# A change to a kernel

A Trainium2 kernel in raw Bass. Each change is traced through the code before it is run; then its result is given, and at the end why.

## The inputs

From the reference program:

~~~python
D_MODEL = 1024
BATCH = 1
SEQ = 1024
DEPTH = 1
N_META = 16
HEAD_DIM = 64
CONF_HEADS = 8
SC_HEADS = 8
CONF_W = CONF_HEADS * HEAD_DIM
SC_W = SC_HEADS * HEAD_DIM
MIX_W = CONF_W + SC_W
PROJ_W = 2 * CONF_W + 3 * SC_W
CONF_KERNEL = 31
SC_KERNEL = 3
N_GROUPS = 4
EXPERTS_PER_GROUP = 8
N_EXPERTS = N_GROUPS * EXPERTS_PER_GROUP
TOP_K_EXPERT = 2
D_EXPERT = 512
MOE_BLOCK = 256
EPS = 1e-6
kernel_name = "hymba_conformer_shortconv_hier_moe"
_drawn_inputs = setup_inputs
def setup_inputs(seed: int = 0) -> dict:
    key = jax.random.key(seed)
    ks = jax.random.split(key, 20)
    f32 = jnp.float32
    nrm = lambda k, shape, scale: jax.random.normal(k, shape, f32) * scale
    return {
        "x": nrm(ks[0], (BATCH, SEQ, D_MODEL), 1.0),
        "meta_tokens": nrm(ks[1], (N_META, D_MODEL), 1.0),
        "norm_mix_g": 1.0 + nrm(ks[2], (DEPTH, D_MODEL), 0.02),
        "w_in": nrm(ks[3], (DEPTH, D_MODEL, PROJ_W), D_MODEL ** -0.5),
        "conf_dw_w": nrm(ks[4], (DEPTH, CONF_KERNEL, CONF_W), CONF_KERNEL ** -0.5),
        "conf_dw_b": nrm(ks[5], (DEPTH, CONF_W), 0.02),
        "conf_ln_g": 1.0 + nrm(ks[6], (DEPTH, CONF_W), 0.02),
        "conf_ln_b": nrm(ks[7], (DEPTH, CONF_W), 0.02),
        "sc_conv_w": nrm(ks[8], (DEPTH, SC_KERNEL, SC_W), SC_KERNEL ** -0.5),
        "w_out": nrm(ks[9], (DEPTH, MIX_W, D_MODEL), MIX_W ** -0.5),
        "norm_ffn_g": 1.0 + nrm(ks[10], (DEPTH, D_MODEL), 0.02),
        "w_router_group": nrm(ks[11], (DEPTH, D_MODEL, N_GROUPS), D_MODEL ** -0.5),
        "b_router_group": nrm(ks[12], (DEPTH, N_GROUPS), 0.01),
        "w_router_expert": nrm(ks[13], (DEPTH, D_MODEL, N_EXPERTS), D_MODEL ** -0.5),
        "b_router_expert": nrm(ks[14], (DEPTH, N_EXPERTS), 0.01),
        "w_exp_gate": nrm(ks[15], (DEPTH, N_EXPERTS, D_MODEL, D_EXPERT), D_MODEL ** -0.5),
        "w_exp_up": nrm(ks[16], (DEPTH, N_EXPERTS, D_MODEL, D_EXPERT), D_MODEL ** -0.5),
        "w_exp_down": nrm(ks[17], (DEPTH, N_EXPERTS, D_EXPERT, D_MODEL), D_EXPERT ** -0.5),
        "final_norm_g": 1.0 + nrm(ks[18], (D_MODEL,), 0.02),
    }
def setup_inputs(seed=0):
    import zlib
    import numpy as np
    out = dict(_drawn_inputs(seed))
    spreads = {}
    factors = {'conf_ln_g': 3.148,
     'conf_ln_b': 3.46,
     'norm_ffn_g': 2.668,
     'b_router_group': 5.206,
     'b_router_expert': 5.513,
     'final_norm_g': 2.913}
    for name, (base, spread) in spreads.items():
        noise = np.random.default_rng([zlib.crc32(name.encode()), seed]).standard_normal(out[name].shape)
        drawn = base * np.exp(spread * noise) if base else spread * noise
        out[name] = __import__('jax').numpy.asarray(drawn.astype(out[name].dtype))
    for name, factor in factors.items():
        out[name] = (out[name] * factor).astype(out[name].dtype)
    return out
~~~

## The kernel

This version passes the check below. Parts that the changes do not touch are left out, as marked.

~~~python
import concourse.bass as bass
from concourse import mybir
from concourse.alu_op_type import AluOpType as ALU
ACT = mybir.ActivationFunctionType
AX = mybir.AxisListType
F32 = mybir.dt.float32
F32R = mybir.dt.float32r
I32 = mybir.dt.int32
U32 = mybir.dt.uint32
P = 128
D = 1024
KD = D // P
META = 16
SEQ = 1024
NT = SEQ // P
TG = META + SEQ
CW = 512
NJ = CW // P
TAPS, STAPS = 31, 3
# ... lines 20 to 23 left out
NCH = TAPS + 3 + STAPS
CB, LG, LB, SW = TAPS, TAPS + 1, TAPS + 2, TAPS + 3
NG, NEG = 4, 8
NE = NG * NEG
NL = NG + NE
F = 512
# ... lines 30 to 36 stand in the diff
    def __init__(self, eng, sem):
        self.eng, self.sem, self.n, self.term = eng, sem, 0, None
    def value(self):
        return self.n if self.term is None else self.term + self.n
    def step(self, ins):
        ins.then_inc(self.sem, 1)
        self.n += 1
        self.eng.wait_ge(self.sem, self.value())
# ... lines 45 to 47 left out
    def end(self, trips):
        assert self.n - self.saved == self.per, (self.n - self.saved, self.per)
        self.n = self.saved + self.per * trips
        self.term = None
def trunk(nc, x, meta, w_in, chan, g_mix, w_out, g_ffn, w_rt, b_rt, w_gate, w_up, w_down, g_fin, out):
    hn_rows = nc.dram_tensor("hn_rows", (SEQ, D), F32).ap()
    y_rows = nc.dram_tensor("y_rows", (2 * SEQ, D), F32).ap()
    R1, R2, R3, R4, ST, SM = 0, 66560, 107520, 140288, 157056, 206208
    base0 = (nc.sbuf_base + 31) // 32 * 32
    def at(name, shape, dt, offset):
        return nc.alloc_sbuf_tensor_at(name, shape, dt, offset=base0 + offset)
# ... lines 59 to 73 left out
    mix = at("mix", [P, KD, SEQ], F32, R3)
    r = Bump(R3, R4)
    x_in = r("x_in", [P, 2, D])
    x_sc = r("x_sc", [P, 2, D])
    g_mix_b = r("g_mix_b", [P, D])
    r = Bump(R4, ST)
    a_buf = r("a_buf", [P, PAD + TG])
    cv = r("cv", [P, TG])
# ... lines 82 to 96 stand in the diff
    r = Bump(R4, ST)
    tri = r("tri", [P, P])
    ones = r("ones", [P, P])
# ... lines 100 to 105 left out
    asg_id = r("asg_id", [P, 2, NT])
    a1 = r("a1", [P, NT, NG, NEG])
    a2 = r("a2", [P, NT, NG, NEG])
    a12 = r("a12", [P, NT, NE])
    before = r("before", [P, NT + 1, NE])
    pos = r("pos", [P, NT, NE])
# ... lines 112 to 121 stand in the diff
    g_key = r("g_key", [P, NT, NG])
    sel = r("sel", [P, NT, NEG])
    sel2 = r("sel2", [P, NT, NEG])
    key = r("key", [P, NT, NEG])
    o1 = r("o1", [P, NT, NEG])
# ... lines 127 to 132 stand in the diff
    ro_i = r("ro_i", [P, 2, NT], I32)
    sl_f = r("sl_f", [P, 2, NT])
    ro_f = r("ro_f", [P, 2, NT])
    nblk = r("nblk", [P, NE])
# ... lines 137 to 144 left out
    gu_hi = at("gu_hi", [P, GUC, D], F32R, R1)
    gu_lo = at("gu_lo", [P, GUC, D], F32R, R1 + GUC * D * 4)
# ... lines 147 to 153 left out
    x_g = r("x_g", [P, D])
    y_sb = r("y_sb", [P, D])
    hid = r("hid", [P, F])
# ... lines 157 to 166 stand in the diff
    ones_cw = r("ones_cw", [P, P])
    chan_sb = r("chan_sb", [P, NJ * NCH])
    logit = r("logit", [P, NT, NL])
    w_rt_sb = r("w_rt_sb", [P, KD, NL])
    b_rt_b = r("b_rt_b", [P, NL])
    stat = r("stat", [P, 3, 32])
    eps = r("eps", [P, 1])
    gidx = r("gidx", [P, SLOTS], I32)
    sidx = r("sidx", [P, SLOTS], I32)
    wgt = r("wgt", [P, SLOTS])
    gidx_cur = r("gidx_cur", [P, 1], I32)
    sidx_cur = r("sidx_cur", [P, 1], I32)
    slot_tab = r("slot_tab", [1, 3 * SLOTS + 1], I32)
    ps = nc.alloc_psum_tensor("ps", [P, 8, 512], F32)
# ... lines 181 to 184 left out
    g3_in = sem("g3_in")
    x_full = [sem(f"x_full{i}") for i in range(2)]
    wi_full = [sem(f"wi_full{i}") for i in range(ROLES)]
    wo_full = [sem(f"wo_full{i}") for i in range(KD)]
    xr_full = [sem(f"xr_full{i}") for i in range(2)]
    hn_out = [sem(f"hn_out{i}") for i in range(2)]
    st_full = [sem(f"st_full{i}") for i in range(GUC + DNC)]
# ... lines 192 to 195 left out
    dve_own = sem("dve_own")
# ... lines 197 to 207 left out
    ev_dve = sem("ev_dve")
    conv_done = sem("conv_done")
    mean_done = sem("mean_done")
    cent_done = sem("cent_done")
    sq_done = sem("sq_done")
    var_done = sem("var_done")
    std_done = sem("std_done")
    nrm_done = sem("nrm_done")
    silu_done = sem("silu_done")
# ... lines 217 to 221 left out
    h_done = sem("h_done")
    hroot = sem("hroot")
    hn_done = sem("hn_done")
    hturned = sem("hturned")
    hnt_done = sem("hnt_done")
    rt_done = sem("rt_done")
    lg_done = sem("lg_done")
# ... lines 229 to 232 left out
    inv_in = sem("inv_in")
    inv_out = sem("inv_out")
# ... lines 235 to 237 left out
    gu_h = sem("gu_h")
    gu_l = sem("gu_l")
    dn_h = sem("dn_h")
    dn_l = sem("dn_l")
    gu_used = sem("gu_used")
    dn_used = sem("dn_used")
    idx_ok = sem("idx_ok")
# ... lines 245 to 248 left out
    xt_l = sem("xt_l")
# ... lines 250 to 253 left out
    ht_l = sem("ht_l")
    y_ev = sem("y_ev")
    y_out = sem("y_out")
    ys_full = [sem(f"ys_full{i}") for i in range(NT)]
    z_done = sem("z_done")
    froot = sem("froot")
    o_done = sem("o_done")
    o_out = [sem(f"o_out{i}") for i in range(2)]
    WO_SLOT = [5, 6, 7, 8, 9, 10, 11, 0]
# ... lines 263 to 268 stand in the diff
    block = block_cm.__enter__()
    @block.sync
    def _(sp):
# ... lines 272 to 274 left out
        sp.dma_start(g_mix_b[:], g_mix.partition_broadcast(P)).then_inc(param_in[0], 16)
        for q in (GL, UU):
            sp.dma_start(stage[:, q, :], w_in[q]).then_inc(wi_full[q], 16)
        sp.dma_start(chan_sb[:], chan).then_inc(param_in[1], 16)
        with sp.Fori(0, 3) as i:
            for half in range(2):
                sp.wait_ge(scaled, 2 * i + half + 1)
                sp.dma_start(x_in[:, half, :], x[bass.ds((2 * i + half + 1) * P, P), :]).then_inc(x_full[half], 16)
        sp.wait_ge(scaled, 7)
        sp.dma_start(x_in[:, 0, :], x[7 * P:8 * P, :]).then_inc(x_full[0], 16)
        for q in (CC, VV, BB):
            sp.dma_start(stage[:, q, :], w_in[q]).then_inc(wi_full[q], 16)
        for k in range(KD - 1):
            sp.dma_start(stage[:, WO_SLOT[k], :], w_out[k * P:(k + 1) * P, :]).then_inc(wo_full[k], 16)
        sp.dma_start(w_rt_sb[:], w_rt.rearrange("(k p) n -> p k n", p=P)).then_inc(param_in[2], 16)
        sp.dma_start(b_rt_b[:], b_rt.partition_broadcast(P)).then_inc(param_in[3], 16)
        with sp.Fori(0, NJ - 1) as j:
            for q in range(ROLES):
                sp.wait_ge(wi_l, ROLES * j + q + 1)
                sp.dma_start(stage[:, q, :], w_in[bass.ds(ROLES * j + ROLES + q, 1)].rearrange("a p n -> (a p) n")).then_inc(wi_full[q], 16)
        sp.wait_ge(wi_l, ROLES * NJ)
        sp.dma_start(stage[:, WO_SLOT[7], :], w_out[7 * P:8 * P, :]).then_inc(wo_full[7], 16)
        sp.wait_ge(proj, NJ * ROLES * 3)
        sp.dma_start(g_ffn_b[:], g_ffn.partition_broadcast(P)).then_inc(g2_in, 16)
        for t in range(2):
            sp.dma_start(x_res[:, t, :], x[t * P:(t + 1) * P, :]).then_inc(xr_full[t], 16)
        def load_expert(e, first, n, waits):
            for c in range(first, first + n):
                if waits is not None:
# ... lines 304 to 313 left out
                sp.dma_start(stage[:, c, :], ap).then_inc(st_full[c], 16)
        sp.wait_ge(wo_l, KD)
        load_expert(0, 0, GUC + DNC, None)
        with sp.Fori(0, 3) as i:
            for par in range(2):
                sp.wait_ge(hn_done, 2 * i + par + 1)
                sp.dma_start(hn_rows[bass.ds((2 * i + par) * P, P), :], hn[:, par, :]).then_inc(hn_out[par], 16)
                sp.dma_start(x_res[:, par, :], x[bass.ds((2 * i + par + 2) * P, P), :]).then_inc(xr_full[par], 16)
        for t in (6, 7):
            sp.wait_ge(hn_done, t + 1)
            sp.dma_start(hn_rows[t * P:(t + 1) * P, :], hn[:, t % 2, :]).then_inc(hn_out[t % 2], 16)
        load_expert(1, 0, GUC, (gu_l, 0))
        with sp.Fori(0, NE - 2) as e:
            load_expert(e + 2, 0, GUC, (gu_l, e * GUC + GUC))
# ... lines 328 to 343 stand in the diff
    def _(pool):
        own = Tally(pool, pool_own)
        nc.gpsimd.memset(x_in[:, 0, :], 0.0).then_inc(meta_zero, 1)
        own.step(nc.gpsimd.memset(ident[:], 0.0))
        nc.gpsimd.affine_select(out=ident[:], in_=ident[:], compare_op=ALU.not_equal, fill=1.0, base=0,
                                pattern=[[-1, P]], channel_multiplier=1).then_inc(consts, 1)
        nc.gpsimd.memset(ones_cw[:], 1.0 / CW).then_inc(consts, 1)
        for k in range(KD):
# ... lines 352 to 358 stand in the diff
                                pattern=[[1, P]], channel_multiplier=-1).then_inc(rconsts, 1)
        for ap, pattern, base, cm in (
                (iota_r[:], [[1, P]], 0, 0), (iota_s[:], [[1, SLOTS]], 0, 0), (part[:], [[0, 1]], 0, 1),
                (part1[:], [[0, 1]], 1, 1), (rev[:], [[-1, NEG]], NEG, 0), (thr[:], [[P, 7], [0, NE]], P, 0),
# ... lines 363 to 373 stand in the diff
        def gather(g, copies):
            if not isinstance(g, int) or g:
                pool.wait_ge(xt_done, g)
            nc.gpsimd.tensor_copy(gidx_cur[:], column(gidx, g)).then_inc(idx_ok, 1)
            pool.wait_ge(idx_ok, copies)
            nc.gpsimd.indirect_dma_start(out=x_g[:], out_offset=None, in_=hn_rows,
# ... lines 380 to 386 stand in the diff
            nc.gpsimd.indirect_dma_start(out=y_rows,
# ... lines 388 to 400 stand in the diff
        act.wait_ge(eps_ok, 1)
        def mean_root(src, junk_out, column, done):
            ssq = stat[:, 0, bass.ds(column, 1)] if not isinstance(column, int) else stat[:, 0, column:column + 1]
            rt = stat[:, 1, bass.ds(column, 1)] if not isinstance(column, int) else stat[:, 1, column:column + 1]
            own.step(nc.scalar.activation(junk_out, src, ACT.Square, accum_out=ssq))
            nc.scalar.activation(rt, ssq, ACT.Sqrt, bias=eps[:], scale=1.0 / D).then_inc(done, 1)
        def a0_root(n, half):
            if not isinstance(n, int) or n >= 2:
                act.wait_ge(turned, n - 1)
            act.wait_ge(x_full[half], 16 * ((n + (2 - half)) // 2) if isinstance(n, int) else n)
# ... lines 411 to 418 left out
        def wi_split(q, full):
            act.wait_ge(wi_full[q], full)
            nc.scalar.copy(wi_hi[:, q, :], stage[:, q, :]).then_inc(wi_h, 1)
# ... lines 422 to 442 left out
        def body_a(j, split_next):
            for b, (t0, n) in enumerate(BLK):
                act.wait_ge(proj, 15 * j + b + 1)
                nc.scalar.activation(sig[:, t0:t0 + n], ps[:, b, 0:n], ACT.Sigmoid).then_inc(ev_act, 1)
# ... lines 447 to 450 left out
            for b, (t0, n) in enumerate(BLK):
                act.wait_ge(proj, 15 * j + 6 + b + 1)
                nc.scalar.copy(c_sb[:, t0:t0 + n], ps[:, b, 0:n]).then_inc(ev_act, 1)
# ... lines 454 to 459 left out
        with act.Fori(0, NJ - 1) as j:
            body_a(j, True)
        body_a(NJ - 1, False)
        act.wait_ge(proj, NJ * 15)
# ... lines 464 to 529 stand in the diff
        act.wait_ge(exp_in, 2)
        nc.scalar.activation(vec[:, 5, :], vec[:, 4, :], ACT.Exp).then_inc(exp_out, 1)
        def gu_split(e1, c, used):
            if used is not None:
                act.wait_ge(gu_used, used + c + 1)
            act.wait_ge(st_full[c], e1 * 16 + 16)
            nc.scalar.copy(gu_hi[:, c, :], stage[:, c, :]).then_inc(gu_h, 1)
        def xt_copy(count):
            act.wait_ge(xt_done, count)
            for b in range(2):
                ins = nc.scalar.copy(xt_hi[:, 4 * b:4 * b + 4, :], ps[:, 4 + b, :].rearrange("p (k c) -> p k c", c=P))
# ... lines 541 to 551 stand in the diff
            ins.then_inc(y_ev, 1)
        act.wait_ge(op_done, NT)
# ... lines 554 to 560 stand in the diff
            beg = act.value_load(slot_tab[0:1, bass.ds(g + SLOTS, 1)], min_val=0, max_val=1) if not first_step else 1
            end = act.value_load(slot_tab[0:1, bass.ds(g + 2 * SLOTS, 1)] if not first_step else
                                 slot_tab[0:1, 2 * SLOTS:2 * SLOTS + 1], min_val=0, max_val=1)
            with act.If(end > 0):
# ... lines 565 to 568 left out
            with act.Else():
                if not first_step:
                    ht_copy(s)
                else:
                    act.wait_ge(gu_used, 1)
            act.wait_ge(gu_used, g * GUC + GUC)
            nc.scalar.activation(sil[:], ps[:, 0, :], ACT.Silu).then_inc(sil_done, 1)
            xt_copy(g + 2)
            def dn_split():
                for c in range(DNC):
                    if not first_step:
                        act.wait_ge(dn_used, s * DNC + c + 1)
                    act.wait_ge(st_full[GUC + c], e * 16 + 16)
                    nc.scalar.copy(dn_hi[:, c, :], stage[:, GUC + c, :]).then_inc(dn_h, 1)
            if first_step:
                dn_split()
# ... lines 585 to 601 stand in the diff
    def _(dve):
        own = Tally(dve, dve_own)
        v = nc.vector
        v.memset(eps[:], EPS).then_inc(eps_ok, 1)
        v.memset(a_buf[:, 0:PAD], 0.0).then_inc(ev_dve, 3)
        def a0_scale(n, half):
# ... lines 608 to 610 left out
            v.scalar_tensor_tensor(out=x_sc[:, half, :], in0=x_in[:, half, :], scalar=col(2), in1=g_mix_b[:],
                                   op0=ALU.mult, op1=ALU.mult).then_inc(scaled, 1)
# ... lines 613 to 622 left out
        def wi_low(q, count):
            dve.wait_ge(wi_h, count)
            v.tensor_tensor(wi_lo[:, q, :], stage[:, q, :], wi_hi[:, q, :].bitcast(F32), ALU.subtract).then_inc(wi_l, 1)
# ... lines 626 to 643 left out
        def body_a(j, split_next):
# ... lines 645 to 650 left out
            def taps(lo, hi):
                y = line(0)
                for k in range(lo, hi):
# ... lines 654 to 658 left out
                    if k == TAPS - 1:
                        ins.then_inc(conv_done, 1)
                        dve.wait_ge(conv_done, j + 1)
# ... lines 662 to 667 left out
            for b, (t0, n) in enumerate(BLK):
                dve.wait_ge(ev_act, 6 * j + b + 1)
                dve.wait_ge(proj, 15 * j + 3 + b + 1)
                v.tensor_tensor(a_buf[:, PAD + t0:PAD + t0 + n], ps[:, 3 + b, 0:n], sig[:, t0:t0 + n],
                                ALU.mult).then_inc(ev_dve, 1)
            low(UU)
            dve.wait_ge(ev_dve, 9 * j + 6)
# ... lines 675 to 677 left out
            for b, (t0, n) in enumerate(BLK):
                dve.wait_ge(ev_act, 6 * j + 3 + b + 1)
                dve.wait_ge(proj, 15 * j + 9 + b + 1)
                v.tensor_tensor(cv[:, t0:t0 + n], ps[:, 3 + b, 0:n], c_sb[:, t0:t0 + n], ALU.mult).then_inc(ev_dve, 1)
            low(VV)
            dve.wait_ge(ev_dve, 9 * j + 9)
# ... lines 684 to 691 left out
            for b, (t0, n) in enumerate(BLK):
# ... lines 693 to 699 left out
                v.tensor_tensor(seg, ps[:, b, skip:n], seg, ALU.mult).then_inc(ev_dve, 1)
            low(BB)
            taps(13, TAPS)
        with dve.Fori(0, NJ - 1) as j:
            own.loop(j, TAPS - 1 + STAPS)
# ... lines 705 to 725 stand in the diff
        def h_rows(t, par, full):
            dve.wait_ge(xr_full[par], full)
            dve.wait_ge(op_done, t + 1)
            hs = rows(t)
            for b in range(2):
# ... lines 731 to 764 stand in the diff
        lg_g = logit[:, :, 0:NG]
        lg_e = logit[:, :, NG:NL].rearrange("p t (g e) -> p t g e", g=NG)
        def spread(ap, n):
            return ap.unsqueeze(2).broadcast_to([P, ap.shape[1], n])
# ... lines 769 to 772 left out
        v.tensor_tensor(g_sh[:], lg_g, spread(m_g, NG), ALU.subtract).then_inc(exp_in, 1)
# ... lines 774 to 784 left out
        step(v.scalar_tensor_tensor(out=sel2[:], in0=o1[:], scalar=-3.0e38, in1=sel[:], op0=ALU.mult, op1=ALU.add))
        step(v.tensor_reduce(m_2, sel2[:], AX.X, ALU.max))
        v.tensor_tensor(diff, m_2, m_1, ALU.subtract).then_inc(exp_in, 1)
# ... lines 788 to 791 left out
        v.tensor_tensor(a12[:], flat1, flat2, ALU.add).then_inc(a_ready, 1)
        dve.wait_ge(exp_out, 2)
        step(v.tensor_reduce(g_sum, g_ex[:], AX.X, ALU.add))
        step(v.reciprocal(g_top, g_sum))
        step(v.tensor_scalar(den, q_e, 1.0, None, ALU.add))
# ... lines 797 to 802 stand in the diff
        for t in range(NT):
            step(v.tensor_tensor(before[:, t + 1, :], tot[:, t, :], before[:, t, :], ALU.add))
        step(v.tensor_tensor(pos[:], ps[:, 7, 0:256].rearrange("p (t e) -> p t e", e=NE), before[:, 0:NT, :], ALU.add))
# ... lines 806 to 814 left out
        v.tensor_scalar(slot_tab[0:1, 3 * SLOTS:3 * SLOTS + 1], s_end[0:1, NE - 1:NE], -1.0, None, ALU.add).then_inc(tab_in, 1)
        step(v.scalar_tensor_tensor(out=dest[:], in0=over_tiles(s_beg[:]), scalar=float(P), in1=pos[:],
                                    op0=ALU.mult, op1=ALU.add))
# ... lines 818 to 822 left out
        step(v.tensor_scalar(ro_i[:], dd_i[:], P - 1, None, ALU.bitwise_and))
        step(v.tensor_copy(sl_f[:], sl_i[:]))
# ... lines 825 to 836 stand in the diff
        step(v.tensor_copy(v_f[:], v_i[:]))
        step(v.tensor_tensor(gidx[:], v_f[:], inv[:], ALU.add))
        step(v.tensor_tensor(sidx[:], vm[:], inv[:], ALU.add))
        dve.wait_ge(tab_out, 1)
        v.tensor_copy(slot_tab[0:1, 0:3 * SLOTS].rearrange("p (k s) -> p k s", s=SLOTS),
                      ps[0:1, 5, 0:3 * P].rearrange("p (k s) -> p k s", s=P)[:, :, 0:SLOTS]).then_inc(tables, 1)
        def gu_low(e1, c):
            dve.wait_ge(gu_h, e1 * GUC + c + 1)
            v.tensor_tensor(gu_lo[:, c, :], stage[:, c, :], gu_hi[:, c, :].bitcast(F32), ALU.subtract).then_inc(gu_l, 1)
        def xt_low(count):
            dve.wait_ge(xt_h, count)
            for b in range(2):
                ins = v.tensor_tensor(xt_lo[:, 4 * b:4 * b + 4, :], split8(ps[:, 4 + b, :]),
                                      xt_hi[:, 4 * b:4 * b + 4, :].bitcast(F32), ALU.subtract)
            ins.then_inc(xt_l, 1)
# ... lines 852 to 861 stand in the diff
            beg = dve.value_load(slot_tab[0:1, bass.ds(g + SLOTS, 1)], min_val=0, max_val=1) if not first_step else 1
            end = dve.value_load(slot_tab[0:1, bass.ds(g + 2 * SLOTS, 1)] if not first_step else
                                 slot_tab[0:1, 2 * SLOTS:2 * SLOTS + 1], min_val=0, max_val=1)
            with dve.If(end > 0):
# ... lines 866 to 869 left out
            with dve.Else():
                if not first_step:
                    ht_low(s)
                else:
                    dve.wait_ge(gu_used, 1)
            dve.wait_ge(sil_done, g + 1)
            v.tensor_tensor(hid[:], ps[:, 1, :], sil[:], ALU.mult).then_inc(hid_done, 1)
            xt_low(g + 2)
            def dn_low():
                for c in range(DNC):
                    dve.wait_ge(dn_h, e * DNC + c + 1)
                    v.tensor_tensor(dn_lo[:, c, :], stage[:, GUC + c, :], dn_hi[:, c, :].bitcast(F32),
                                    ALU.subtract).then_inc(dn_l, 1)
            if first_step:
                dn_low()
            else:
                with dve.If(beg > 0):
                    dn_low()
# ... lines 888 to 914 stand in the diff
    def _(pe):
        mm = nc.tensor.matmul
        def three(o, s_hi, s_lo, m_hi_, m_lo_, start, stop):
            mm(o, s_hi, m_hi_, start=start, stop=False)
# ... lines 919 to 926 left out
        def a0_turn(n, half):
# ... lines 928 to 930 left out
            turn(x_sc[:, half, :], 2 * half, False).then_inc(turned, 1)
# ... lines 932 to 938 left out
        with pe.Fori(0, NJ) as j:
            for q in range(ROLES):
                pe.wait_ge(wi_l, ROLES * j + q + 1)
                for b, (t0, n) in enumerate(BLK):
                    if q == GL:
                        pe.wait_ge(ev_dve, 9 * j + b + 1)
                    elif q == CC:
                        pe.wait_ge(ev_act, 6 * j + b + 1)
                    elif q == VV:
                        pe.wait_ge(ev_dve, 9 * j + 3 + b + 1)
                    elif q == BB:
                        pe.wait_ge(ev_act, 6 * j + 3 + b + 1)
                    for k in range(KD):
# ... lines 952 to 967 stand in the diff
            if not isinstance(t, int) or t >= 2:
                pe.wait_ge(h_done, t - 1)
            for b in range(2):
                for k in range(KD):
                    ins = three(ps[:, 2 * par + b, :], m_hi[:, par, k, :], m_lo[:, par, k, :],
                                wo_hi[:, k, 512 * b:512 * b + 512], wo_lo[:, k, 512 * b:512 * b + 512], k == 0, k == KD - 1)
            ins.then_inc(op_done, 1)
        def turn_h(t, par):
            pe.wait_ge(hn_done, t + 1)
# ... lines 977 to 988 stand in the diff
        out_proj(0, 0)
        out_proj(1, 1)
        turn_h(0, 0)
# ... lines 992 to 1002 stand in the diff
        mm(ps[:, 7, 0:256], tri[:], a_all, start=True, stop=True)
        mm(ps[:, 7, 256:512], ones[:], a_all, start=True, stop=True).then_inc(ranks, 1)
        pe.wait_ge(tab_in, 1)
# ... lines 1006 to 1014 stand in the diff
            pe.wait_ge(gathered, count * 16)
# ... lines 1016 to 1022 stand in the diff
        def gate_up(g, e, middle):
            pe.wait_ge(xt_l, g + 1)
            if middle is not None:
                pe.wait_ge(hid_done, middle + 1)
            for c in range(GUC):
                pe.wait_ge(gu_l, e * GUC + c + 1)
                for kk in range(2):
                    k = 2 * (c // 2) + kk
                    cols = slice(512 * kk, 512 * kk + 512)
                    ins = three(ps[:, c % 2, :], xt_hi[:, k, :], xt_lo[:, k, :], gu_hi[:, c, cols], gu_lo[:, c, cols],
                                k == 0, k == KD - 1)
                ins.then_inc(gu_used, 1)
                if c == 3 and middle is not None:
# ... lines 1036 to 1042 stand in the diff
                    cols = slice(512 * n, 512 * n + 512)
                    ins = three(ps[:, 2 + n, :], ht_hi[:, c, :], ht_lo[:, c, :], dn_hi[:, c, cols], dn_lo[:, c, cols],
# ... lines 1045 to 1056 stand in the diff
                gate_up(s + 1, e, s)
                pe.wait_ge(xt_l, s + 2)
                turn_x(s + 3)
# ... lines 1060 to 1091 left out
~~~

## The check

Each version is built for the chip and then run in the instruction-level simulator with its race detector on. The run must end, and the outputs must be finite and agree with the reference within bounds. A version can fail by a data race, a semaphore race, a deadlock, NaN or inf, wrong values, a read of memory that it has not written, or a refusal by the build. The simulator fills memory that was never written with NaN and refuses most reads of bytes that still belong to an earlier tile.

## Change 1, to the kernel above

~~~diff
--- before.py
+++ after.py
@@ -30,7 +30,8 @@
 KF = F // P
 GUC, DNC = 8, 4
 MAXB = 2 * SEQ // P
-SLOTS = 48
+MAX_LAST = NE + MAXB - 2
+SLOTS = MAX_LAST + 4
 EPS = 1e-6
 OOB = 4096
 class Tally:
@@ -82,15 +83,15 @@
     sig = r("sig", [P, TG])
     c_sb = r("c_sb", [P, TG])
     r = Bump(R4, ST)
-    sq = r("sq", [P, NJ, 512])
-    std = r("std", [P, 512])
-    rstd = r("rstd", [P, 512])
+    sq = r("sq", [P, 2, NJ, 512])
     wo_hi = at("wo_hi", [P, KD, D], F32R, R1)
     wo_lo = at("wo_lo", [P, KD, D], F32R, R1 + KD * D * 4)
     r = Bump(R2, R3)
     m_hi = r("m_hi", [P, 2, KD, P], F32R)
     m_lo = r("m_lo", [P, 2, KD, P], F32R)
     x_res = r("x_res", [P, 2, D])
+    std = at("std", [P, 2, 512], F32, r.o)
+    rstd = at("rstd", [P, 2, 512], F32, r.o + 4096)
     hn = r("hn", [P, 2, D])
     hn_t = r("hn_t", [P, KD, P])
     g_ffn_b = r("g_ffn_b", [P, D])
@@ -112,10 +113,11 @@
     dest = r("dest", [P, NT, NE])
     prod = r("prod", [P, NT, NE])
     more = r("more", [P, 7, NE])
+    b_sq = r("b_sq", [P, D])
     r = Bump(R2, R3)
-    one_r = r("one_r", [P, 2 * NT, P])
+    one_r = r("one_r", [P, 2 * NT, P], F32R)
     one_s = r("one_s", [P, 2 * NT, SLOTS])
-    val_s = r("val_s", [P, 2 * NT, 2, SLOTS])
+    val_s = r("val_s", [P, 2 * NT, 3, SLOTS], F32R)
     g_sh = r("g_sh", [P, NT, NG])
     g_ex = r("g_ex", [P, NT, NG])
     g_one = r("g_one", [P, NT, NG])
@@ -127,6 +129,9 @@
     o2 = r("o2", [P, NT, NEG])
     vec = r("vec", [P, 12, NT])
     wk = r("wk", [P, 2, NT])
+    wk_hi = r("wk_hi", [P, 2, NT], F32R)
+    wk_lo = r("wk_lo", [P, 2, NT], F32R)
+    w_inv = r("w_inv", [P, SLOTS])
     dd = r("dd", [P, 2, NT])
     dd_i = r("dd_i", [P, 2, NT], I32)
     sl_i = r("sl_i", [P, 2, NT], I32)
@@ -157,10 +162,8 @@
     sil = r("sil", [P, F])
     r = Bump(R1, R3)
     ys = r("ys", [P, NT, 2, D])
-    g_fin_b = r("g_fin_b", [P, D])
-    z = r("z", [P, 2, D])
-    o_sb = r("o_sb", [P, 2, D])
     f_sq = r("f_sq", [P, D])
+    g_fin_b = at("g_fin_b", [P, D], F32, R2 + 2 * DNC * D * 4)
     stage = at("stage", [P, GUC + DNC, D], F32, ST)
     r = Bump(SM, SM + 6624)
     ident = r("ident", [P, P])
@@ -263,6 +266,8 @@
     A0C, BC, FC = 0, 9, 17
     def rows(t):
         return mix[:, :, bass.ds(t * P, P)] if not isinstance(t, int) else mix[:, :, t * P:(t + 1) * P]
+    def half(h):
+        return slice(512 * h, 512 * h + 512)
     def split8(ap):
         return ap.rearrange("p (k c) -> p k c", c=P)
     block_cm = nc.Block()
@@ -328,16 +333,17 @@
             load_expert(e + 1, GUC, DNC, (dn_l, e * DNC))
         load_expert(NE - 1, GUC, DNC, (dn_l, DNC * (NE - 2)))
         sp.wait_ge(tables, 1)
-        last = sp.value_load(slot_tab[0:1, 3 * SLOTS:3 * SLOTS + 1], min_val=NE - 1, max_val=SLOTS - 2)
+        last = sp.value_load(slot_tab[0:1, 3 * SLOTS:3 * SLOTS + 1], min_val=NE - 1, max_val=MAX_LAST)
+        sp.wait_ge(xt_l, last + 2)
+        sp.wait_ge(gu_used, last * GUC + GUC)
+        sp.dma_start(g_fin_b[:], g_fin.partition_broadcast(P)).then_inc(g3_in, 16)
         sp.wait_ge(y_out, last * 16 + 16)
         for t in range(NT):
             for k in range(2):
                 sp.dma_start(ys[:, t, k, :], y_rows[k * SEQ + t * P:k * SEQ + (t + 1) * P, :]).then_inc(ys_full[t], 16)
-            if t == 0:
-                sp.dma_start(g_fin_b[:], g_fin.partition_broadcast(P)).then_inc(g3_in, 16)
         for t in range(NT):
             sp.wait_ge(o_done, t + 1)
-            sp.dma_start(out[t * P:(t + 1) * P, :], o_sb[:, t % 2, :]).then_inc(o_out[t % 2], 16)
+            sp.dma_start(out[t * P:(t + 1) * P, :], ys[:, t, 1, :]).then_inc(o_out[t % 2], 16)
         for h in range(2):
             sp.wait_ge(o_out[h], 16 * NT // 2)
     @block.gpsimd
@@ -352,7 +358,7 @@
             pool.wait_ge(wo_h, k + 1)
             nc.gpsimd.tensor_tensor(wo_lo[:, k, :], stage[:, WO_SLOT[k], :], wo_hi[:, k, :].bitcast(F32),
                                     ALU.subtract).then_inc(wo_l, 1)
-        pool.wait_ge(silu_done, 2)
+        pool.wait_ge(var_done, 2)
         nc.gpsimd.memset(ones[:], 1.0).then_inc(rconsts, 1)
         own.step(nc.gpsimd.memset(tri[:], 1.0))
         nc.gpsimd.affine_select(out=tri[:], in_=tri[:], compare_op=ALU.is_gt, fill=0.0, base=0,
@@ -363,11 +369,14 @@
                 (asg_id[:], [[SEQ, 2], [P, NT]], 1, 1)):
             nc.gpsimd.iota(ap, pattern=pattern, base=base, channel_multiplier=cm,
                            allow_small_or_imprecise_dtypes=True).then_inc(rconsts, 1)
+        for c in range(GUC):
+            pool.wait_ge(gu_h, c + 1)
+            nc.gpsimd.tensor_tensor(gu_lo[:, c, :], stage[:, c, :], gu_hi[:, c, :].bitcast(F32), ALU.subtract).then_inc(gu_l, 1)
         pool.wait_ge(tables, 1)
         for h in range(2):
             pool.wait_ge(hn_out[h], 16 * NT // 2)
         nc.gpsimd.memset(x_g[:], 0.0).then_inc(xg_zero, 1)
-        last = pool.value_load(slot_tab[0:1, 3 * SLOTS:3 * SLOTS + 1], min_val=NE - 1, max_val=SLOTS - 2)
+        last = pool.value_load(slot_tab[0:1, 3 * SLOTS:3 * SLOTS + 1], min_val=NE - 1, max_val=MAX_LAST)
         pool.wait_ge(xg_zero, 1)
         def column(table, g):
             return table[:, g:g + 1] if isinstance(g, int) else table[:, bass.ds(g, 1)]
@@ -380,7 +389,8 @@
                                          in_offset=bass.IndirectOffsetOnAxis(ap=gidx_cur[:, 0:1].bitcast(U32), axis=0),
                                          bounds_check=g + SEQ - 1, oob_is_err=False).then_inc(gathered, 16)
         def scatter(g, copies):
-            pool.wait_ge(y_out, g * 16)
+            if not isinstance(g, int) or g:
+                pool.wait_ge(y_out, g * 16)
             nc.gpsimd.tensor_copy(sidx_cur[:], column(sidx, g)).then_inc(idx_ok, 1)
             pool.wait_ge(idx_ok, copies)
             pool.wait_ge(y_ev, g + 1)
@@ -388,13 +398,15 @@
                                          out_offset=bass.IndirectOffsetOnAxis(ap=sidx_cur[:, 0:1].bitcast(U32), axis=0),
                                          in_=y_sb[:], in_offset=None,
                                          bounds_check=g + 2 * SEQ - 1, oob_is_err=False).then_inc(y_out, 16)
-        gather(0, 1)
-        gather(1, 2)
-        with pool.Fori(0, SLOTS - 2) as i:
+        for g in range(3):
+            gather(g, g + 1)
+        gather(3, 4)
+        scatter(0, 5)
+        with pool.Fori(1, MAX_LAST) as i:
             with pool.If(i < last):
-                gather(i + 2, 2 * i + 3)
-                scatter(i, 2 * i + 4)
-        scatter(last, 2 * last + 3)
+                gather(i + 3, 2 * i + 4)
+                scatter(i, 2 * i + 5)
+        scatter(last, 2 * last + 4)
     @block.scalar
     def _(act):
         own = Tally(act, act_own)
@@ -464,66 +476,52 @@
         for k in range(KD):
             act.wait_ge(wo_full[k], 16)
             nc.scalar.copy(wo_hi[:, k, :], stage[:, WO_SLOT[k], :]).then_inc(wo_h, 1)
-        for h in range(2):
-            cols = slice(512 * h, 512 * h + 512)
-            act.wait_ge(cent_done, h + 1)
-            if h:
-                act.wait_ge(var_done, h)
-            for j in range(NJ):
-                ins = nc.scalar.activation(sq[:, j, :], mix[:, j, cols], ACT.Square)
-            ins.then_inc(sq_done, 1)
-            act.wait_ge(var_done, h + 1)
-            if h:
-                act.wait_ge(nrm_done, h)
-            nc.scalar.activation(std[:], ps[:, 2 + h, :], ACT.Sqrt, bias=eps[:]).then_inc(std_done, 1)
-        for h in range(2):
-            cols = slice(512 * h, 512 * h + 512)
-            act.wait_ge(nrm_done, h + 1)
-            for j in range(NJ):
-                c = j * NCH
-                ins = nc.scalar.activation(mix[:, j, cols], mix[:, j, cols], ACT.Silu, bias=chan_sb[:, c + LB:c + LB + 1],
-                                           scale=chan_sb[:, c + LG:c + LG + 1])
-            ins.then_inc(silu_done, 1)
         def m_split(t, par):
             if not isinstance(t, int) or t >= 2:
                 act.wait_ge(op_done, t - 1)
             nc.scalar.copy(m_hi[:, par], rows(t)).then_inc(mh_done, 1)
-        def b_root(t, par):
-            act.wait_ge(h_done, t + 1)
-            if isinstance(t, int):
-                if t >= 2:
-                    act.wait_ge(hn_out[par], 16 * (t // 2))
-            else:
-                act.wait_ge(hn_out[par], (t - par) * 8)
-            mean_root(rows(t), split8(hn[:, par, :]), t + BC, hroot)
-        def hnt_copy(t):
-            act.wait_ge(hturned, t + 1)
-            if not isinstance(t, int) or t >= 1:
-                act.wait_ge(rt_done, t)
-            for b in range(2):
-                ins = nc.scalar.copy(hn_t[:, 4 * b:4 * b + 4, :], ps[:, 4 + b, :].rearrange("p (k c) -> p k c", c=P))
-            ins.then_inc(hnt_done, 1)
-        act.wait_ge(silu_done, 2)
+        def squares(h):
+            act.wait_ge(cent_done, h + 1)
+            for j in range(NJ):
+                nc.scalar.activation(sq[:, h, j, :], mix[:, j, half(h)], ACT.Square).then_inc(sq_done, 1)
+        def deviation(h):
+            act.wait_ge(var_done, h + 1)
+            nc.scalar.activation(std[:, h, :], ps[:, 6 + h, :], ACT.Sqrt, bias=eps[:]).then_inc(std_done, 1)
+        def ln_silu(h):
+            act.wait_ge(nrm_done, h + 1)
+            for j in range(NJ):
+                c = j * NCH
+                ins = nc.scalar.activation(mix[:, j, half(h)], mix[:, j, half(h)], ACT.Silu,
+                                           bias=chan_sb[:, c + LB:c + LB + 1], scale=chan_sb[:, c + LG:c + LG + 1])
+            ins.then_inc(silu_done, 1)
+            act.wait_ge(silu_done, h + 1)
+        squares(0)
+        squares(1)
+        deviation(0)
+        deviation(1)
+        ln_silu(0)
         act.wait_ge(ev_dve, 3 + 9 * NJ)
         m_split(0, 0)
         m_split(1, 1)
-        b_root(0, 0)
+        ln_silu(1)
+        def b_root(t):
+            act.wait_ge(h_done, t + 1)
+            mean_root(rows(t), split8(b_sq[:]), t + BC, hroot)
+        def hnt_copy(t):
+            act.wait_ge(hturned, t + 1)
+            for b in range(2):
+                ins = nc.scalar.copy(hn_t[:, 4 * b:4 * b + 4, :], split8(ps[:, 4 + b, :]))
+            ins.then_inc(hnt_done, 1)
+        b_root(0)
         with act.Fori(0, 3) as i:
             own.loop(i, 2)
             for k in range(2):
                 m_split(2 * i + 2 + k, k)
-                act.wait_ge(hturned, 2 * i + k + 1)
-                act.wait_ge(rt_done, 2 * i + k)
-                for b in range(2):
-                    ins = nc.scalar.copy(hn_t[:, 4 * b:4 * b + 4, :], ps[:, 4 + b, :].rearrange("p (k c) -> p k c", c=P))
-                ins.then_inc(hnt_done, 1)
-                par = 1 - k
-                act.wait_ge(h_done, 2 * i + k + 2)
-                act.wait_ge(hn_out[par], 16 * i + 16 * k)
-                mean_root(rows(2 * i + 1 + k), split8(hn[:, par, :]), 2 * i + 1 + k + BC, hroot)
+                hnt_copy(2 * i + k)
+                b_root(2 * i + 1 + k)
             own.end(3)
         hnt_copy(6)
-        b_root(7, 1)
+        b_root(7)
         hnt_copy(7)
         act.wait_ge(exp_in, 1)
         nc.scalar.activation(g_ex[:], g_sh[:], ACT.Exp).then_inc(exp_out, 1)
@@ -541,11 +539,10 @@
             ins.then_inc(xt_h, 1)
         def ht_copy(s):
             act.wait_ge(ht_done, s + 1)
-            act.wait_ge(dn_used, s * DNC)
             nc.scalar.copy(ht_hi[:], ps[:, 6, :].rearrange("p (k c) -> p k c", c=P)).then_inc(ht_h, 1)
-        def y_copy(s):
+        def y_copy(s, copies):
             act.wait_ge(dn_used, s * DNC + DNC)
-            act.wait_ge(y_out, s * 16)
+            act.wait_ge(idx_ok, copies)
             for n in range(2):
                 ins = nc.scalar.activation(y_sb[:, 512 * n:512 * n + 512], ps[:, 2 + n, :], ACT.Copy,
                                            scale=wgt[:, bass.ds(s, 1)])
@@ -554,7 +551,7 @@
         for c in range(GUC):
             gu_split(0, c, None)
         act.wait_ge(tables, 1)
-        last = act.value_load(slot_tab[0:1, 3 * SLOTS:3 * SLOTS + 1], min_val=NE - 1, max_val=SLOTS - 2)
+        last = act.value_load(slot_tab[0:1, 3 * SLOTS:3 * SLOTS + 1], min_val=NE - 1, max_val=MAX_LAST)
         def body_c(s, first_step):
             g = 0 if first_step else s + 1
             e = act.value_load(slot_tab[0:1, bass.ds(g, 1)], min_val=0, max_val=NE - 1) if not first_step else 0
@@ -585,17 +582,17 @@
             else:
                 with act.If(beg > 0):
                     dn_split()
-                y_copy(s)
+                y_copy(s, 2 * s + 5)
         xt_copy(1)
         body_c(None, True)
-        with act.Fori(0, SLOTS - 2) as s:
+        with act.Fori(0, MAX_LAST) as s:
             with act.If(s < last):
                 body_c(s, False)
         ht_copy(last)
-        y_copy(last)
+        y_copy(last, 2 * last + 4)
         for t in range(NT):
             act.wait_ge(z_done, t + 1)
-            own.step(nc.scalar.activation(f_sq[:], z[:, t % 2, :], ACT.Square, accum_out=stat[:, 0, FC + t:FC + t + 1]))
+            own.step(nc.scalar.activation(f_sq[:], ys[:, t, 0, :], ACT.Square, accum_out=stat[:, 0, FC + t:FC + t + 1]))
             nc.scalar.activation(stat[:, 1, FC + t:FC + t + 1], stat[:, 0, FC + t:FC + t + 1], ACT.Sqrt, bias=eps[:],
                                  scale=1.0 / D).then_inc(froot, 1)
     @block.vector
@@ -705,21 +702,23 @@
             body_a(j, True)
             own.end(NJ - 1)
         body_a(NJ - 1, False)
-        for h in range(2):
-            cols = slice(512 * h, 512 * h + 512)
+        def center(h):
             dve.wait_ge(mean_done, h + 1)
             for j in range(NJ):
-                ins = v.tensor_tensor(mix[:, j, cols], mix[:, j, cols], ps[:, h, :], ALU.subtract)
+                ins = v.tensor_tensor(mix[:, j, half(h)], mix[:, j, half(h)], ps[:, 4 + h, :], ALU.subtract)
             ins.then_inc(cent_done, 1)
-        for h in range(2):
-            cols = slice(512 * h, 512 * h + 512)
+        def normalise(h):
             dve.wait_ge(std_done, h + 1)
-            own.step(v.reciprocal(rstd[:], std[:]))
-            dve.wait_ge(sq_done, h + 1)
+            own.step(v.reciprocal(rstd[:, h, :], std[:, h, :]))
+            dve.wait_ge(sq_done, NJ * (h + 1))
             for j in range(NJ):
-                ins = v.tensor_tensor(mix[:, j, cols], mix[:, j, cols], rstd[:], ALU.mult)
+                ins = v.tensor_tensor(mix[:, j, half(h)], mix[:, j, half(h)], rstd[:, h, :], ALU.mult)
             ins.then_inc(nrm_done, 1)
             dve.wait_ge(nrm_done, h + 1)
+        center(0)
+        center(1)
+        normalise(0)
+        normalise(1)
         def m_low(t, par):
             dve.wait_ge(mh_done, t + 1)
             v.tensor_tensor(m_lo[:, par], rows(t), m_hi[:, par].bitcast(F32), ALU.subtract).then_inc(ml_done, 1)
@@ -731,34 +730,44 @@
                 ins = v.tensor_tensor(hs[:, 4 * b:4 * b + 4, :], split8(ps[:, 2 * par + b, :]),
                                       split8(x_res[:, par, 512 * b:512 * b + 512]), ALU.add)
             ins.then_inc(h_done, 1)
-        def hn_rows_of(t, par):
+        def hn_rows_of(t, par, stored):
             col = (lambda k: stat[:, k, bass.ds(t + BC, 1)]) if not isinstance(t, int) else (lambda k: stat[:, k, BC + t:BC + t + 1])
             dve.wait_ge(hroot, t + 1)
+            if stored is not None:
+                dve.wait_ge(hn_out[par], stored)
             own.step(v.reciprocal(col(2), col(1)))
             v.scalar_tensor_tensor(out=hn[:, par, :], in0=rows(t), scalar=col(2), in1=g_ffn_b[:],
                                    op0=ALU.mult, op1=ALU.mult).then_inc(hn_done, 1)
-        def logits(t):
+        def logits(t, par):
             dve.wait_ge(rt_done, t + 1)
             o = logit[:, bass.ds(t, 1), :].rearrange("p a n -> p (a n)") if not isinstance(t, int) else logit[:, t, :]
-            v.tensor_tensor(o, ps[:, 6, 0:NL], b_rt_b[:], ALU.add).then_inc(lg_done, 1)
+            v.tensor_tensor(o, ps[:, 6 + par, 0:NL], b_rt_b[:], ALU.add).then_inc(lg_done, 1)
         dve.wait_ge(g2_in, 16)
         dve.wait_ge(param_in[3], 16)
         m_low(0, 0)
         m_low(1, 1)
         h_rows(0, 0, 16)
-        hn_rows_of(0, 0)
-        with dve.Fori(0, 3) as i:
+        hn_rows_of(0, 0, None)
+        m_low(2, 0)
+        h_rows(1, 1, 16)
+        hn_rows_of(1, 1, None)
+        m_low(3, 1)
+        logits(0, 0)
+        h_rows(2, 0, 32)
+        hn_rows_of(2, 0, 16)
+        with dve.Fori(0, 2) as i:
             own.loop(i, 2)
             for k in range(2):
-                m_low(2 * i + 2 + k, k)
-                h_rows(2 * i + 1 + k, 1 - k, 16 * i + 16 + 16 * k)
-                hn_rows_of(2 * i + 1 + k, 1 - k)
-                logits(2 * i + k)
-            own.end(3)
+                m_low(2 * i + 4 + k, k)
+                logits(2 * i + 1 + k, 1 - k)
+                h_rows(2 * i + 3 + k, 1 - k, 16 * i + 32 + 16 * k)
+                hn_rows_of(2 * i + 3 + k, 1 - k, 16 * i + 16 + 16 * k)
+            own.end(2)
+        logits(5, 1)
         h_rows(7, 1, 64)
-        hn_rows_of(7, 1)
-        logits(6)
-        logits(7)
+        hn_rows_of(7, 1, 48)
+        logits(6, 0)
+        logits(7, 1)
         dve.wait_ge(lg_done, NT)
         dve.wait_ge(rconsts, 9)
         step = own.step
@@ -797,6 +806,8 @@
         step(v.reciprocal(r_den, den))
         step(v.tensor_tensor(wk[:, 0, :], g_top, r_den, ALU.mult))
         step(v.tensor_tensor(wk[:, 1, :], wk[:, 0, :], q_e, ALU.mult))
+        step(v.tensor_copy(wk_hi[:], wk[:]))
+        step(v.tensor_tensor(wk_lo[:], wk[:], wk_hi[:].bitcast(F32), ALU.subtract))
         step(v.memset(before[:, 0, :], 0.0))
         dve.wait_ge(ranks, 1)
         tot = ps[:, 7, 256:512].rearrange("p (t e) -> p t e", e=NE)
@@ -825,12 +836,14 @@
         step(v.tensor_copy(ro_f[:], ro_i[:]))
         v.tensor_tensor(one_r[:], over_tiles(iota_r[:], 2 * NT), spread(ro_f[:].rearrange("p k t -> p (k t)"), P), ALU.is_equal).then_inc(inv_in, 1)
         step(v.tensor_tensor(one_s[:], over_tiles(iota_s[:], 2 * NT), spread(sl_f[:].rearrange("p k t -> p (k t)"), SLOTS), ALU.is_equal))
-        for k, a in enumerate((asg_id, wk)):
-            v.tensor_tensor(val_s[:, :, k, :], one_s[:], spread(a[:].rearrange("p k t -> p (k t)"), SLOTS), ALU.mult).then_inc(inv_in, 1)
+        for k, a in enumerate((asg_id, wk_hi, wk_lo)):
+            v.tensor_tensor(val_s[:, :, k, :], one_s[:], spread(a[:].bitcast(F32).rearrange("p k t -> p (k t)"), SLOTS),
+                            ALU.mult).then_inc(inv_in, 1)
         dve.wait_ge(inv_out, 1)
         step(v.tensor_scalar(vm[:], ps[:, 6, 0:SLOTS], -1.0, None, ALU.add))
         step(v.tensor_scalar(inv[:], ps[:, 6, 0:SLOTS], 0.0, float(OOB), ALU.is_equal, ALU.mult))
-        step(v.tensor_copy(wgt[:], ps[:, 6, SLOTS:2 * SLOTS]))
+        step(v.tensor_copy(w_inv[:], ps[:, 6, SLOTS:2 * SLOTS]))
+        step(v.tensor_tensor(wgt[:], ps[:, 6, 2 * SLOTS:3 * SLOTS], w_inv[:], ALU.add))
         step(v.tensor_scalar(v_f[:], vm[:], 0.0, None, ALU.max))
         step(v.tensor_copy(v_i[:], v_f[:]))
         step(v.tensor_scalar(v_i[:], v_i[:], SEQ - 1, None, ALU.bitwise_and))
@@ -852,10 +865,9 @@
         def ht_low(s):
             dve.wait_ge(ht_h, s + 1)
             v.tensor_tensor(ht_lo[:], split8(ps[:, 6, :]), ht_hi[:].bitcast(F32), ALU.subtract).then_inc(ht_l, 1)
-        for c in range(GUC):
-            gu_low(0, c)
+        dve.wait_ge(gu_l, GUC)
         dve.wait_ge(tables, 1)
-        last = dve.value_load(slot_tab[0:1, 3 * SLOTS:3 * SLOTS + 1], min_val=NE - 1, max_val=SLOTS - 2)
+        last = dve.value_load(slot_tab[0:1, 3 * SLOTS:3 * SLOTS + 1], min_val=NE - 1, max_val=MAX_LAST)
         def body_c(s, first_step):
             g = 0 if first_step else s + 1
             e = dve.value_load(slot_tab[0:1, bass.ds(g, 1)], min_val=0, max_val=NE - 1) if not first_step else 0
@@ -888,27 +900,22 @@
                 dve.nop()
         xt_low(1)
         body_c(None, True)
-        with dve.Fori(0, SLOTS - 2) as s:
+        with dve.Fori(0, MAX_LAST) as s:
             with dve.If(s < last):
                 body_c(s, False)
         ht_low(last)
         def f_out(t):
-            par = t % 2
             dve.wait_ge(froot, t + 1)
             step(v.reciprocal(stat[:, 2, FC + t:FC + t + 1], stat[:, 1, FC + t:FC + t + 1]))
-            if t >= 2:
-                dve.wait_ge(o_out[par], 16 * (t // 2))
-            v.scalar_tensor_tensor(out=o_sb[:, par, :], in0=z[:, par, :], scalar=stat[:, 2, FC + t:FC + t + 1],
+            v.scalar_tensor_tensor(out=ys[:, t, 1, :], in0=ys[:, t, 0, :], scalar=stat[:, 2, FC + t:FC + t + 1],
                                    in1=g_fin_b[:], op0=ALU.mult, op1=ALU.mult).then_inc(o_done, 1)
         dve.wait_ge(g3_in, 16)
         for t in range(NT):
-            par = t % 2
             dve.wait_ge(ys_full[t], 32)
-            if t >= 2:
-                dve.wait_ge(o_done, t - 1)
-            step(v.tensor_tensor(split8(z[:, par, :]), rows(t), split8(ys[:, t, 0, :]), ALU.add))
-            v.tensor_tensor(z[:, par, :], z[:, par, :], ys[:, t, 1, :], ALU.add).then_inc(z_done, 1)
+            step(v.tensor_tensor(split8(ys[:, t, 0, :]), rows(t), split8(ys[:, t, 0, :]), ALU.add))
+            v.tensor_tensor(ys[:, t, 0, :], ys[:, t, 0, :], ys[:, t, 1, :], ALU.add).then_inc(z_done, 1)
             if t >= 1:
+                dve.wait_ge(z_done, t + 1)
                 f_out(t - 1)
         f_out(NT - 1)
     @block.tensor
@@ -952,16 +959,17 @@
                         ins = three(ps[:, 3 * (q % 2) + b, 0:n], wi_hi[:, q, k * P:(k + 1) * P], wi_lo[:, q, k * P:(k + 1) * P],
                                     xn_hi[:, k, t0:t0 + n], xn_lo[:, k, t0:t0 + n], k == 0, k == KD - 1)
                     ins.then_inc(proj, 1)
-        pe.wait_ge(conv_done, NJ)
-        pe.wait_ge(ev_dve, 3 + 9 * NJ)
+        pe.wait_ge(ev_dve, 3 + 9 * (NJ - 1) + 6)
+        for j in range(NJ):
+            pe.wait_ge(conv_done, j + 1)
+            for h in range(2):
+                ins = mm(ps[:, 4 + h, :], ones_cw[:], mix[:, j, half(h)], start=j == 0, stop=j == NJ - 1)
+                if j == NJ - 1:
+                    ins.then_inc(mean_done, 1)
         for h in range(2):
             for j in range(NJ):
-                ins = mm(ps[:, h, :], ones_cw[:], mix[:, j, 512 * h:512 * h + 512], start=j == 0, stop=j == NJ - 1)
-            ins.then_inc(mean_done, 1)
-        for h in range(2):
-            pe.wait_ge(sq_done, h + 1)
-            for j in range(NJ):
-                ins = mm(ps[:, 2 + h, :], ones_cw[:], sq[:, j, :], start=j == 0, stop=j == NJ - 1)
+                pe.wait_ge(sq_done, h * NJ + j + 1)
+                ins = mm(ps[:, 6 + h, :], ones_cw[:], sq[:, h, j, :], start=j == 0, stop=j == NJ - 1)
             ins.then_inc(var_done, 1)
         def out_proj(t, par):
             pe.wait_ge(ml_done, t + 1)
@@ -977,12 +985,10 @@
             if not isinstance(t, int) or t >= 1:
                 pe.wait_ge(hnt_done, t)
             turn(hn[:, par, :], 4, False).then_inc(hturned, 1)
-        def router(t):
+        def router(t, par):
             pe.wait_ge(hnt_done, t + 1)
-            if not isinstance(t, int) or t >= 1:
-                pe.wait_ge(lg_done, t)
             for k in range(KD):
-                ins = mm(ps[:, 6, 0:NL], hn_t[:, k, :], w_rt_sb[:, k, :], start=k == 0, stop=k == KD - 1)
+                ins = mm(ps[:, 6 + par, 0:NL], hn_t[:, k, :], w_rt_sb[:, k, :], start=k == 0, stop=k == KD - 1)
             ins.then_inc(rt_done, 1)
         pe.wait_ge(wo_l, KD)
         pe.wait_ge(param_in[2], 16)
@@ -992,11 +998,11 @@
         with pe.Fori(0, 3) as i:
             for k in range(2):
                 out_proj(2 * i + 2 + k, k)
-                router(2 * i + k)
+                router(2 * i + k, k)
                 turn_h(2 * i + 1 + k, 1 - k)
-        router(6)
+        router(6, 0)
         turn_h(7, 1)
-        router(7)
+        router(7, 1)
         pe.wait_ge(rconsts, 9)
         pe.wait_ge(a_ready, 1)
         a_all = a12[:].rearrange("p t e -> p (t e)")
@@ -1006,9 +1012,9 @@
         for k in range(3):
             ins = mm(ps[0:1, 5, k * P:(k + 1) * P], tab[:, k:k + 1], ident[:], start=True, stop=True)
         ins.then_inc(tab_out, 1)
-        pe.wait_ge(inv_in, 3)
+        pe.wait_ge(inv_in, 4)
         for a in range(2 * NT):
-            ins = mm(ps[:, 6, 0:2 * SLOTS], one_r[:, a, :], val_s[:, a].rearrange("p k s -> p (k s)"),
+            ins = mm(ps[:, 6, 0:3 * SLOTS], one_r[:, a, :], val_s[:, a].rearrange("p k s -> p (k s)"),
                      start=a == 0, stop=a == 2 * NT - 1)
         ins.then_inc(inv_out, 1)
         def turn_x(count):
@@ -1016,7 +1022,6 @@
             turn(x_g[:], 4, True).then_inc(xt_done, 1)
         def turn_hid(s):
             pe.wait_ge(hid_done, s + 1)
-            pe.wait_ge(ht_l, s)
             for k in range(KF):
                 ins = nc.tensor.transpose(ps[:, 6, k * P:(k + 1) * P], hid[:, k:F:KF], ident[:])
             ins.then_inc(ht_done, 1)
@@ -1036,7 +1041,6 @@
                     turn_hid(middle)
         def down(s, e):
             pe.wait_ge(ht_l, s + 1)
-            pe.wait_ge(y_ev, s)
             for c in range(DNC):
                 pe.wait_ge(dn_l, e * DNC + c + 1)
                 for n in range(2):
@@ -1045,12 +1049,12 @@
                                 c == 0, c == DNC - 1)
                 ins.then_inc(dn_used, 1)
         pe.wait_ge(tables, 1)
-        last = pe.value_load(slot_tab[0:1, 3 * SLOTS:3 * SLOTS + 1], min_val=NE - 1, max_val=SLOTS - 2)
+        last = pe.value_load(slot_tab[0:1, 3 * SLOTS:3 * SLOTS + 1], min_val=NE - 1, max_val=MAX_LAST)
         turn_x(1)
         gate_up(0, 0, None)
         pe.wait_ge(xt_l, 1)
         turn_x(2)
-        with pe.Fori(0, SLOTS - 2) as s:
+        with pe.Fori(0, MAX_LAST) as s:
             with pe.If(s < last):
                 e = pe.value_load(slot_tab[0:1, bass.ds(s + 1, 1)], min_val=0, max_val=NE - 1)
                 e_before = pe.value_load(slot_tab[0:1, bass.ds(s, 1)], min_val=0, max_val=NE - 1)
~~~

### Trace

Step 1. The hunks in order.
- SLOTS 48 to 50, with MAX_LAST = 32+16-2 = 46.
- `sq` gains a half axis (R4). `std`/`rstd` move to `r.o`, the offset then given to `hn`.
- `b_sq` joins R4. `one_r`/`val_s` become F32R, `val_s` gets a third row, and `wk_hi`, `wk_lo`, `w_inv` are new, in the R2 bump.
- `z`/`o_sb` go, `g_fin_b` and `f_sq` move, and there is a helper `half`.
- SP loads `g_fin_b` earlier and stores from `ys`.
- Pool waits `var_done` instead of `silu_done`, makes expert 0's `gu_lo`, and gathers one step earlier.
- ACT: layer norm regrouped, `hn_out`, `rt_done`, `dn_used`, `y_out` waits removed, `idx_ok` wait added.
- DVE: router pipeline reordered, weight split, final stage in place.
- PE: mean in banks 4, 5, variance in 6, 7, router in 6+par, waits on `lg_done`, `ht_l`, `y_ev` removed.

Step 2. Mean and variance. `pe.wait_ge(ev_dve, 3 + 9 * (NJ - 1) + 6)` is 36: memset 3, 27 for three bodies, then the GLU and `cv` triples of j=3. Bank 3+b was last read by that `cv` triple, so 4 and 5 are free; the BB evictions read banks 0 to 2. Does `m_split` see BB's products? ACT waits 39 first. `sq_done` runs 1..8 and PE waits h*4+j+1; DVE waits 4 and 8 before scaling `mix`. `sq` takes 16384 of R4's 16768 bytes, and its earlier tenants `a_buf`, `cv`, `sig`, `c_sb` were last used before `cent_done`. Pool's `var_done` 2 follows every PE read of `sq`. This group is ordered.

Step 3. `std` over `hn`. In R2, `m_hi`, `m_lo`, `x_res` take 8192 each, so `hn` starts at R2+24576, `std` takes 24576..28672 and `rstd` 28672..32768. The reciprocal is an `own.step`, and `dve.wait_ge(nrm_done, h + 1)` covers the `rstd` reads, so `hn_rows_of(0)` comes later. `r.o` is defined in left-out lines.

Step 4. Router pipeline. DVE order: m0 m1 h0 hn0 m2 h1 hn1 m3 lg0 h2 hn2, then (m4 lg1 h3 hn3)(m5 lg2 h4 hn4)(m6 lg3 h5 hn5)(m7 lg4 h6 hn6), lg5 h7 hn7 lg6 lg7. Does router(t) overwrite a bank that logits(t-2) still reads? router(2) follows out_proj(4), which waits ml_done 5, after lg0; router(5) follows ml_done 8, after lg3; router(6) follows turn_h(6) on hn_done 7, after lg4; router(7) follows hn_done 8, after lg5. `hn_t` is rewritten after hturned t+1, and turn_h(t) sits behind router(t-1); the Trainium skill's TensorE page says matmuls complete in program order. x_res counts: h3 waits 32, h4 48, h6 64, h7 64, matching SP. Stored counts: hn2 16, hn3 16, hn4 32, hn6 48, hn7 48, each the stores of earlier tiles on that parity. PE's read of `hn` by turn_h(t-2) precedes hnt_copy(t-1), which precedes `hroot` t+1. No cycle appears: m2 needs b_root(0), hn1 needs hnt_copy(0), and lg0 needs out_proj(2) on ml_done 3.

Step 5. `hn_out` waits were removed from ACT. Who now waits for the store of tile 6? SP issues `hn_rows[t*P...]` from `hn[:, 0, :]` at hn_done 7 and never waits on it. DVE's last hn_out[0] wait is 48 (tiles 0, 2, 4), and hn7 uses hn_out[1]. Only Pool waits 64, after `tables`. So R2+24576..28672 has a DMA reader that nothing orders against DVE until then. Does a router buffer reach it?

Step 6. The R2 bump in bytes, unpadded: `one_r` 8192; `one_s` 16*50*4 = 3200, total 11392; `val_s` 16*3*50*4 = 9600, total 20992; `g_sh`, `g_ex`, `g_one`, `g_key` 512, 21504; `sel`, `sel2`, `key`, `o1`, `o2` 1280, 22784; `vec` 384, 23168; `wk`, `wk_hi`, `wk_lo` 192, 23360; `w_inv` 200, 23560; `dd` to `ro_f` six times 64, 23944; `nblk` 128, 24072. That leaves 504 bytes below `hn`. Lines 137 to 144 are left out, but `s_beg`, `s_end`, `tab`, `vm`, `inv`, `v_f`, `v_i` are used and declared nowhere printed. The SM list is complete, and the six left-out R4 lines match `iota_r`, `iota_s`, `part`, `part1`, `rev`, `thr`. Eight lines remain for those seven names. `vm`, `inv`, `v_f`, `v_i` pair with [P, SLOTS] operands, 200 bytes each, 800 together. If they continue this bump, 24072+800 = 24872 already passes 24576, and the two [P, NE] tables add 256. Before the change the same point was 8192+3072+6144 and then 512+1280+384+64+384+128, that is 20160, so the tail lay inside `x_res`, whose readers are DVE itself.

Step 7. The writes. `step(v.tensor_scalar(vm[:], ps[:, 6, 0:SLOTS], ...))` and its neighbours run before `tables`. The chain to them is lg_done 8, rconsts 9, exp_in/exp_out, a_ready, `ranks`, tab_in, inv_in, inv_out; none passes through hn_out. Many steps separate them from the store, but elapsed time is not an order, and the DMA page says a transfer's data is settled only at its full semaphore count. At least one DVE write thus lands on partition bytes of `hn[:, 0, :]` that tile 6's store may read. That is an unordered write against a DMA read.

Step 8. Inverse matmul: `inv_in` gets 1+3 = 4, PE waits 4; 150 columns fit bank 6; both operands are F32R. asg_id reaches 2048 and the weight is split. The `wgt` add has one PSUM input.

Step 9. Pool indices. Gathers 0..3 give idx_ok 1..4, scatter(0) 5, then gather(i+3) is 2i+4 and scatter(i) 2i+5; the last is 2*last+4. y_copy(s) waits 2s+5, reached only after y_out s*16. gather(last+2) waits xt_done last+2, which PE's s=last-1 trip gives, and column 48 is below 50. gather(3) needs turn_x(3), which xt_copy(3) needs before y_copy(0) anyway. The order holds.

Step 10. Removed waits in the expert loop. down(s) waits ht_l s+1, behind ht_copy(s), behind y_copy(s-1) on ACT. `ht_hi` is covered by y_copy(s-1)'s dn_used 4s. `gu_l`: Pool gives 1..8 and DVE waits 8 before adding its own. `g_fin_b`: waits last+2 and last*8+8 fit the last users of `xt_hi`, though that buffer's place is left out. The in-place `ys` use is ordered by z_done and o_done.

Step 11. Name `half`: if a left-out loop in an engine function binds `half`, the calls would break; those lines are not shown.

Step 12. The leading fault is the grown R2 bump reaching `hn[:, 0, :]` while tile 6's store has no ordered completion, a data race met before the expert phase. It rests on the left-out declarations continuing the bump, which the byte count and the list of names favour. The `half` binding is a lesser risk. The forecast is a data race.

Verdict before the run: it fails with a data race (chance of passing: 24 in 100).

### Result

The version failed with a data race.

~~~text
RaceCondition: Single-core race (core 0)
WRITE(vm_118) without proper synchronization with prior op READ(hn_69) that updates hn_out0 to 64, but this WRITE only waited on hn_out0 >= 48. The prior op is SDMA packets on HWDGE queue of SP (qSPDynamicHW) engines 0,1,2,3,4,5,6,7,8,9,10,11,12,13,14,15 (#68 on engine 0).
Prior Instruction I-327 :  SP DMACopy wait:S[hn_done]>=7 out=[dt.float32@hn_rows_set+786432:[[1024, 128], [1, 1024]]] in=[dt.float32@hn_69_set:[[2048, 128], [1, 1024]]] queue=qSPDynamicHW mode=Copy oob_is_err=True cce_op=AluOpType.bypass single_packet=False ant_dge_precooked=True  update:S[hn_out0]+=16
Current Instruction I-2318 : DVE TensorScalarPtr wait:S[inv_out]>=1 out=[dt.float32@vm_118_set:[[50, 128], [1, 50]]] in=[dt.float32@ps_set+3072:[[4096, 128], [1, 50]], -1] op0=AluOpType.add reverse0=False op1=AluOpType.bypass reverse1=False apply_transpose=False is_tensor_scalar_addr=False is_scalar_tensor_tensor=False is_tensor_tensor_scan=False negate_second_output=False  update:S[dve_own]++1
~~~

## Trying a fix

Steps 5 to 7 found it: `WRITE(vm_118)`, I-2318 on DVE, meets the read of `hn_69` by SP's store I-327 for tile 6, and DVE holds only hn_out0 >= 48 of 64. Waiting for 64 before `vm` keeps the new layout.

~~~diff
--- before.py
+++ after.py
@@ -841,4 +841,5 @@
                             ALU.mult).then_inc(inv_in, 1)
         dve.wait_ge(inv_out, 1)
+        dve.wait_ge(hn_out[0], 16 * NT // 2)
         step(v.tensor_scalar(vm[:], ps[:, 6, 0:SLOTS], -1.0, None, ALU.add))
         step(v.tensor_scalar(inv[:], ps[:, 6, 0:SLOTS], 0.0, float(OOB), ALU.is_equal, ALU.mult))
~~~

All four stores from `hn[:, 0, :]` bring hn_out0 to 64 and depend on nothing later, so the wait ends. Later table writes follow it on DVE. Earlier ones likely end below `hn`, and the tail likely stays below `hn[:, 1, :]` at 28672. The main risk is a second fault in the expert or final phase, not reached before; its counts appear ordered. Chance of passing: 82 in 100.

The patched version passed the check.

The pass confirms that waiting for tile 6's store ends the race; the patched version was not run on a chip. The patch cures the fault, and the order it adds holds back `vm`, the DVE steps behind it and the work on other engines that waits for those steps, so it gives up their overlap with that store. The forecast's ends for the earlier tables and for the tail were guesses at left-out lines.

## Why change 1 failed

A buffer laid over an older one may be written by an engine only after the last DMA that reads the shared bytes has completed. The DMA page gives that order only at the full semaphore count, so a chip could store damaged rows of tile 6 in `hn_rows` (not run).

Before the change no wait for the full count stood ahead of `tables` either: ACT's loop stopped at 48. What protected these lines was the layout, whose tail by the same sum stayed inside `x_res`.

The trace in hindsight. The forecast was right, and by the real cause. Step 5 decided it, with the last `hn_out[0]` wait short of the final count; step 6 then added up the bump. The recount gives the same totals, before and after. Step 6 rested on left-out lines: it guessed that `vm`, `inv`, `v_f` and `v_i` continue the R2 bump, and the message confirms that `vm` reaches `hn`. The patched version differs from this one only by the added wait, so it settles in the simulator the doubt of step 10 on the place of `xt_hi`; that of step 11 on `half` was settled when this version was built.

To carry over. When a change grows buffers in a region that overlays older ones, recompute which bytes of an older buffer the tail now covers, and check that the new writer is ordered, by its own wait, an explicit drain or a chain of waits, after every use of those bytes; for a DMA the DMA page gives this at its full semaphore count.
